# A change to a kernel

A Trainium2 kernel in Tile. Each change is traced through the code before it is run; then its result is given, and at the end why.

## The inputs

From the reference program:

~~~python
D_MODEL = 1024
BATCH = 1
SEQ = 512
DEPTH = 2
CHUNK = 64
Q_BLOCK = 128
EPS = 1e-6
ROPE_THETA = 10000.0
SB_HEAD_DIM = 64
SB_WIDTH = D_MODEL // 2
SB_HEADS = SB_WIDTH // SB_HEAD_DIM
DF_HEAD_DIM = 64
DF_WIDTH = D_MODEL - SB_WIDTH
DF_HEADS = DF_WIDTH // (2 * DF_HEAD_DIM)
MIX_WIDTH = SB_WIDTH + DF_WIDTH
PROJ_WIDTH = 3 * SB_WIDTH + 3 * DF_WIDTH
D_FF = 4 * D_MODEL
kernel_name = "hybrid_stickbreak_diffattn_sqrelu"
_drawn_inputs = setup_inputs
def setup_inputs(seed: int = 0) -> dict:
    key = jax.random.key(seed)
    ks = jax.random.split(key, 14)
    f32 = jnp.float32
    out_scale = (2.0 * DEPTH) ** -0.5
    x = jax.random.normal(ks[0], (BATCH, SEQ, D_MODEL), f32)
    w_in = jax.random.normal(ks[1], (DEPTH, D_MODEL, PROJ_WIDTH), f32) * D_MODEL ** -0.5
    w_o = jax.random.normal(ks[2], (DEPTH, MIX_WIDTH, D_MODEL), f32) * (MIX_WIDTH ** -0.5) * out_scale
    attn_norm = 1.0 + 0.02 * jax.random.normal(ks[3], (DEPTH, D_MODEL), f32)
    subln_norm = 1.0 + 0.02 * jax.random.normal(ks[4], (DEPTH, 2 * DF_HEAD_DIM), f32)
    lam_q1 = 0.1 * jax.random.normal(ks[5], (DEPTH, DF_HEAD_DIM), f32)
    lam_k1 = 0.1 * jax.random.normal(ks[6], (DEPTH, DF_HEAD_DIM), f32)
    lam_q2 = 0.1 * jax.random.normal(ks[7], (DEPTH, DF_HEAD_DIM), f32)
    lam_k2 = 0.1 * jax.random.normal(ks[8], (DEPTH, DF_HEAD_DIM), f32)
    mlp_norm = 1.0 + 0.02 * jax.random.normal(ks[9], (DEPTH, D_MODEL), f32)
    w_ff1 = jax.random.normal(ks[10], (DEPTH, D_MODEL, D_FF), f32) * D_MODEL ** -0.5
    w_ff2 = jax.random.normal(ks[11], (DEPTH, D_FF, D_MODEL), f32) * (D_FF ** -0.5) * out_scale
    final_norm = 1.0 + 0.02 * jax.random.normal(ks[12], (D_MODEL,), f32)
    return {"x": x, "w_in": w_in, "w_o": w_o, "attn_norm": attn_norm,
            "subln_norm": subln_norm, "lam_q1": lam_q1, "lam_k1": lam_k1,
            "lam_q2": lam_q2, "lam_k2": lam_k2, "mlp_norm": mlp_norm,
            "w_ff1": w_ff1, "w_ff2": w_ff2, "final_norm": final_norm}
def setup_inputs(seed=0):
    import zlib
    import numpy as np
    out = dict(_drawn_inputs(seed))
    spreads = {}
    factors = {'attn_norm': 4.3, 'subln_norm': 8.0, 'mlp_norm': 3.566, 'final_norm': 2.888}
    for name, (base, spread) in spreads.items():
        noise = np.random.default_rng([zlib.crc32(name.encode()), seed]).standard_normal(out[name].shape)
        drawn = base * np.exp(spread * noise) if base else spread * noise
        out[name] = __import__('jax').numpy.asarray(drawn.astype(out[name].dtype))
    for name, factor in factors.items():
        out[name] = (out[name] * factor).astype(out[name].dtype)
    return out
~~~

## The kernel

This version passes the check below. Parts that the changes do not touch are left out, as marked.

~~~python
import math
from contextlib import ExitStack
import concourse.bass as bass
import concourse.tile as tile
from concourse import mybir
from concourse.masks import make_identity
from concourse._compat import with_exitstack
F32 = mybir.dt.float32
F32R = mybir.dt.float32r
BF16 = mybir.dt.bfloat16
AF = mybir.ActivationFunctionType
ALU = mybir.AluOpType
AX = mybir.AxisListType
PSUM = bass.MemoryType.PSUM
P = 128
S = 512
D = 1024
L = 2
FF = 4096
KC = D // P
FC = FF // P
GROUPS = 4
GP = FC // GROUPS // 2
EPS = 1e-6
SCALE = 0.125
NEG = -1.0e30
MMC = 0.000422
ORDER = ("d0", "d1", "d2", "d3", "s0", "s1", "s2", "s3")
LAG2, LAG3, KSB = 2, 3, 7
MTB = 1
TB = 4
WARM = 10
MAN = ()
_CTX = {}
DLY_R, DLY_D, DLY_S = 3.5, 8.0, 6.0
TAIL, ATT, DENSE, CAP = 6.0, 52.3, 139.9, 0.1
FORMS = ("11", "21", "x1", "22", "x2", "x3", "x4")
SIDE = {"11": 0, "x4": 1, "21": 2, "x3": 3, "x1": 4, "x2": 5, "22": 6}
HOME = {"11": 0, "21": 1, "x1": 0, "22": 2, "x2": 0, "x3": 1, "x4": 0}
CAME = (4, 5, 6, 7, 0, 1, 2, 3)
QUADS = ("11", "12", "22", "21")
HALVES = ("1", "2", "5", "6", "7", "3", "4")
FSLOT = {"11": 1, "21": 3, "x1": 4, "22": 3, "x2": 1, "x3": 0, "x4": 2}
SBQ, SBK, SBV, DFQ, DFK, DFV = (i * 512 for i in range(6))
def _unit_list():
    units = []
    def qk(l, cq, ck, b):
        units.append(("p", l, cq + b * P))
        units.append(("p", l, ck + b * P))
# ... lines 50 to 72 left out
_UNITS = _unit_list()
_AT = {u: i for i, u in enumerate(_UNITS)}
_RING = [i for i, u in enumerate(_UNITS) if u[0] not in "fqz" or u[0] == "z" and u[2] == "4"]
_SLOT = {u: n for n, u in enumerate(_RING)}
_VALS = [(l, c, q) for l in range(L) for c in range(2) for q in QUADS]
_QUAD = [(l, g, q, c) for l in range(L) for g in range(GROUPS) for c in range(GP // 2) for q in QUADS]
class _Weights:
    def __init__(self, nc, dram, rawp, splp):
        self.nc, self.dram, self.rawp = nc, dram, rawp
        self.loaded = self.split = self.used = self.turn = 0
        self.raw, self.tiles, self.home, self.then = {}, {}, {}, {}
        self.depth = 3
        self.free = True
        self.cap = sum(_UNITS[i][1] == 0 for i in _RING)
        self.pools = [splp]
        self.owner = {}
    def load(self, n):
        while self.loaded < min(n, self.cap):
            i = _RING[self.loaded]
            t = self.rawp.tile([P, 1024], F32, tag="raw", name=f"raw{i}")
            self.nc.sync.dma_start(t, self.dram[self.loaded])
            self.raw[i] = t
            self.loaded += 1
    def split_part(self, i, a, b):
# ... lines 97 to 99 left out
        if i not in self.tiles:
# ... lines 101 to 103 left out
            hi = self.pools[k // 2].tile([P, 1024], F32R, tag="whi", name=f"whi{i}")
            lo = self.pools[k // 2].tile([P, 1024], F32R, tag="wlo", name=f"wlo{i}")
# ... lines 106 to 108 left out
        h = nc.scalar.activation(hi[:, a:b], raw[:, a:b], AF.Copy)
        self.last = h, nc.vector.tensor_tensor(
            out=lo[:, a:b], in0=raw[:, a:b], in1=hi[:, a:b].bitcast(F32), op=ALU.subtract)
    def spot(self, i):
        n = 2 * len(self.pools) if _UNITS[i][0] in "fqoz" else 2
        return self.turn % n if self.turn < n else 0
    def do_split(self, n, ahead=None):
        while self.split < min(n, len(_UNITS)):
            i = self.split
            if ahead is not None and i > ahead and self.owner.get(self.spot(i), -1) >= ahead:
                break
            if i in _SLOT:
# ... lines 121 to 127 left out
    def next(self, kind):
        i = self.used
        assert _UNITS[i][0] in kind
        self.used += 1
        if i > 0:
            self.do_split(i + 2 * len(self.pools), i)
        return self.tiles.pop(i)
@with_exitstack
def trunk(ctx, tc, xT, w, wv, w1, w2, gains, gfin, lamv, cos, sin, out):
    nc = tc.nc
    cp = ctx.enter_context(tc.tile_pool(name="cp", bufs=1))
    wraw = ctx.enter_context(tc.tile_pool(name="wraw", bufs=3))
    wspl = ctx.enter_context(tc.tile_pool(name="wspl", bufs=2))
    edge_pool = ctx.enter_context(tc.tile_pool(name="edge", bufs=1, side="right"))
    edge_pool.tile([P, 120], F32, tag="lead2", name="lead2")
    ps = ctx.enter_context(tc.tile_pool(name="ps", bufs=2, space=PSUM))
    banks = {"t": 2, "mm": 2, "s": 3, "o": 1}
    turn = [0]
    def bank(tag, name):
        if tag == "any":
            tag = ("mm", "s", "s", "mm", "s")[turn[0] % 5]
            turn[0] += 1
        return ps.tile([P, 512], F32, tag=tag, name=name, bufs=banks[tag])
    if MAN:
        ctx.enter_context(tc.manual_schedule(engines={getattr(mybir.EngineType, e) for e in MAN}))
    W = _Weights(nc, w, wraw, wspl)
    cp.tile([P, 96], F32, tag="lead", name="lead")
    x = cp.tile([P, KC, S], F32, tag="x", name="x")
    h_hi = cp.tile([P, KC, S], F32R, tag="h_hi", name="h_hi")
    h_lo = cp.tile([P, KC, S], F32R, tag="h_lo", name="h_lo")
    ssq = cp.tile([P, S], F32, tag="ssq", name="ssq")
    rbc = ssq
    cs = cp.tile([P, 2, S], F32, tag="cs", name="cs")
    cos_t, sin_t = cs[:, 0, :], cs[:, 1, :]
    edge = cp.tile([P, S], F32, tag="edge", name="edge")
    ident = edge[:, 384:512]
    lam_sm = cp.tile([P, L, 2], F32, tag="lamsm", name="lam_sm")
    lam_ex = cp.tile([P, L, 2], F32, tag="lamex", name="lam_ex")
    g_all = cp.tile([P, 42], F32, tag="g", name="g_all")
    nc.scalar.dma_start(g_all, gains)
    raws = [wraw.tile([P, 1024], F32, tag="raw", name=f"raw{i}") for i in range(2)]
# ... lines 169 to 173 left out
    W.raw = dict(enumerate(raws))
    W.loaded = 2
    make_identity(nc, ident)
    mhalf = cp.tile([P, 4], F32, tag="mhalf", name="mhalf")
    nc.vector.memset(mhalf, -0.5)
    nc.gpsimd.memset(edge[:, 0:384], 0.0)
    prime = cp.tile([P, 1], F32, tag="prime", name="prime")
    nc.scalar.activation(prime, mhalf[:, 0:1], AF.Exp)
    zeros = edge.bitcast(BF16)
    pw = bank("t", "warm")
    for _ in range(WARM):
        nc.tensor.matmul(pw, zeros[:, 0:128], zeros[:, 128:640], start=True, stop=True)
    def gcol(which, l, c):
        i = {"attn": l * 8, "mlp": 16 + l * 8, "final": 32, "sub": 40 + l}[which] + c
        return g_all[:, i : i + 1]
    nlam = cp.tile([P, L], F32, tag="nlam", name="nlam")
    gsub = cp.tile([P, L], F32, tag="gsub", name="gsub")
    rcol = cp.tile([P, 4], F32, tag="rcol", name="rcol")
    ms = cp.tile([P, 4], F32, tag="ms", name="ms")
    fin = cp.tile([P, 24], F32, tag="fin", name="fin")
    back_col = cp.tile([P, 4], F32, tag="back", name="back_col")
    cp.tile([P, 116], F32, tag="trail", name="trail")
    def split(hi, lo, src):
        nc.scalar.activation(hi, src, AF.Copy)
        nc.vector.tensor_tensor(out=lo, in0=src, in1=hi.bitcast(F32), op=ALU.subtract)
    def make_h(c, g):
        a = nc.scalar.activation(h_hi[:, c, :], x[:, c, :], AF.Copy, scale=g)
        return a, nc.vector.scalar_tensor_tensor(
            out=h_lo[:, c, :], in0=x[:, c, :], scalar=g, in1=h_hi[:, c, :].bitcast(F32),
            op0=ALU.mult, op1=ALU.subtract)
    def add_sq(c, first, sqt, eng=nc.gpsimd):
        if first:
            return nc.scalar.activation(ssq, x[:, c, :], AF.Square), None
        sq = sqt("sq")
        s = nc.scalar.activation(sq, x[:, c, :], AF.Square)
        return s, eng.tensor_tensor(out=ssq, in0=ssq, in1=sq, op=ALU.add)
    def behind(a, b):
        tc.add_manual_dep(a.ins, b.ins.name, mybir.DependencyInfo(
            mybir.DependencyClass.NoSync, mybir.DependencyReason.DATA), reason="order")
    def rms_a(src, inv_n, col, name, floor=None):
        pt = bank("t", "rs_" + name)
        for j in range(4):
            nc.tensor.transpose(pt[:, j * P : (j + 1) * P], src[:, j * P : (j + 1) * P], ident)
        nc.vector.tensor_reduce(out=ms, in_=pt.rearrange("p (j f) -> p j f", j=4), axis=AX.X, op=ALU.add)
        if floor is None:
            nc.vector.tensor_scalar(out=ms, in0=ms, scalar1=inv_n, scalar2=EPS, op0=ALU.mult, op1=ALU.add)
        else:
            nc.vector.scalar_tensor_tensor(out=ms, in0=ms, scalar=inv_n, in1=floor, op0=ALU.mult, op1=ALU.add)
        nc.gpsimd.tensor_tensor(out=col, in0=ms, in1=mhalf, op=ALU.pow)
        return col
    def rms_b(bc, name, col, tag="t"):
        pb = bank(tag, "rb_" + name)
        for j in range(4):
            nc.tensor.transpose(pb[:, j * P : (j + 1) * P], col[:, j : j + 1].to_broadcast([P, P]), ident)
        nc.scalar.copy(bc, pb)
    def three(pt, a, b, first, last, onto=False):
        ah, al = a
        bh, bl = b
        nc.tensor.matmul(pt, ah, bh, start=first, stop=False, skip_group_check=onto)
        nc.tensor.matmul(pt, ah, bl, start=False, stop=False, skip_group_check=onto)
        nc.tensor.matmul(pt, al, bh, start=False, stop=last, skip_group_check=onto)
    def hpair(c):
        return h_hi[:, c, :], h_lo[:, c, :]
    def wpair(u, c, n=P):
        return u[0][:, c * n : (c + 1) * n], u[1][:, c * n : (c + 1) * n]
    def block(name, tag="mm"):
        pt = bank(tag, name)
        u = W.next("px")
        for c in range(KC):
            three(pt, wpair(u, c), hpair(c), c == 0, c == KC - 1)
            yield pt if c == KC - 1 else None
    def constants(a2):
        lam_in = a2.tile([P, L * 4 * 64], F32, tag="t", name="lam_in", bufs=TB)
        nc.sync.dma_start(lam_in, lamv.partition_broadcast(P))
        lam4 = lam_in.rearrange("p (l j d) -> p l j d", l=L, j=4)
        lam_pr = a2.tile([P, L, 2, 128], F32, tag="t", name="lam_pr", bufs=TB)[:, :, :, 0:64]
        for l in range(L):
            for m in range(2):
                nc.vector.tensor_mul(lam_pr[:, l, m, :], lam4[:, l, 2 * m, :], lam4[:, l, 2 * m + 1, :])
                nc.vector.tensor_reduce(out=lam_sm[:, l, m : m + 1], in_=lam_pr[:, l, m, :], axis=AX.X, op=ALU.add)
        nc.scalar.activation(lam_ex.rearrange("p l m -> p (l m)"), lam_sm.rearrange("p l m -> p (l m)"), AF.Exp)
        for l in range(L):
            li = 0.8 - 0.6 * math.exp(-0.3 * l)
            nc.vector.tensor_sub(nlam[:, l : l + 1], lam_ex[:, l, 1:2], lam_ex[:, l, 0:1])
            nc.vector.tensor_scalar_add(nlam[:, l : l + 1], nlam[:, l : l + 1], -li)
            nc.vector.tensor_scalar_mul(gsub[:, l : l + 1], gcol("sub", l, 0), 1.0 - li)
    opened_by = []
    a2 = a3 = md_hi = md_lo = fr = f2 = kept = T_hi = T_lo = F = hxs = right = None
    lo_t, hi_t = slice(0, 256), slice(256, 512)
    MOVES = {"1": (0, hi_t, 0), "2": (4, hi_t, 0), "3": (4, lo_t, 0), "4": (4, hi_t, 1), "5": (0, hi_t, 1),
             "6": (4, lo_t, 1), "7": (0, lo_t, 1)}
    def open_right(nm):
        nonlocal right, fr, f2, kept, T_hi, T_lo, F
        right = ctx.enter_context(ExitStack())
        fr = right.enter_context(tc.tile_pool(name=f"fr{nm}", bufs=1, side="right"))
        f2 = right.enter_context(tc.tile_pool(name=f"f2{nm}", bufs=2, side="right"))
        kept = [[fr.tile([P, 1024], F32, tag=f"q{k}{c}", name=f"q{k}{c}_{nm}") for c in range(2)] for k in range(3)]
        T_hi = fr.tile([P, KC, S], F32R, tag="T_hi", name=f"T_hi{nm}")
        T_lo = fr.tile([P, KC, S], F32R, tag="T_lo", name=f"T_lo{nm}")
        F = [fr.tile([P, 1024], F32, tag=f"F{n}", name=f"F{n}{nm}") for n in range(4)]
        W.pools.append(f2)
    def mover(q, cc):
        k, t, which = MOVES[q]
        a, b = ((h_hi, h_lo), (T_hi, T_lo))[which]
        return a[:, k + cc, t], b[:, k + cc, t]
    def t_part(k, t):
        split(T_hi[:, 4 * k : 4 * k + 4, t], T_lo[:, 4 * k : 4 * k + 4, t], hxs[k][:, :, t])
    def opening(n, eng=nc.vector):
        b12, b11, b22, b21 = (hxs[k][:, :, t] for k in range(2) for t in (lo_t, hi_t))
        if n == 0:
            nc.vector.tensor_sub(b11, b11, b12)
            t_part(0, hi_t)
        elif n == 1:
            nc.vector.tensor_sub(b21, b22, b21)
            nc.vector.tensor_sub(b12, b22, b12)
            nc.vector.scalar_tensor_tensor(
                out=b22, in0=b22, scalar=-1.0, in1=b11, op0=ALU.mult, op1=ALU.subtract)
            t_part(1, lo_t)
        elif n == 2:
            t_part(0, lo_t)
        elif n == 3:
            eng.tensor_add(b21, b21, b11)
            t_part(1, hi_t)
    def paced(d):
        if not W.free:
            tc.add_manual_dep(d.ins, W.last[1].ins.name, mybir.DependencyInfo(
                mybir.DependencyClass.Sync, mybir.DependencyReason.DATA), reason="turn")
    def quadv(l, q, c):
        return wv[(2 * l + c) * len(QUADS) + QUADS.index(q)]
    def fill_v(l, what, c):
        t = kept["xyz".index(what)][c]
        for q in {"y": "17", "z": "2", "x": "563"}[what]:
            W.raw[_AT[("z", l, q, c)]] = t
        paced(nc.sync.dma_start(t, quadv(l, {"y": "11", "z": "12", "x": "21"}[what], c)))
        if what == "x":
            nc.gpsimd.dma_start(t, quadv(l, "22", c), accum_op=ALU.add)
    def sum_v(l, what, c):
        t, by = kept[0][c], kept["xyz".index(what)][c]
        nc.gpsimd.tensor_tensor(out=t, in0=t, in1=by, op=ALU.add)
        if what == "y":
            nc.gpsimd.dma_start(by, quadv(l, "21", c), accum_op=ALU.add)
    def after(unit, fn, *args):
        W.then.setdefault(_AT[unit], []).append(lambda: fn(*args))
    for l in range(L):
        for c in range(2):
            after(("z", l, "5", c), sum_v, l, "y", c)
            after(("z", l, "6", c), sum_v, l, "z", c)
    for l in range(L):
        last = l == L - 1
        with ExitStack() as actx:
            upper = ExitStack()
            ap_ = actx.enter_context(tc.tile_pool(name=f"at{l}", bufs=1))
            vs = ap_.tile([P, 4, 8, P], F32R, tag="vs", name=f"vs{l}")
            vd_hi = ap_.tile([P, 4, 512], F32R, tag="vdh", name=f"vdh{l}")
            vd_lo = ap_.tile([P, 4, 512], F32R, tag="vdl", name=f"vdl{l}")
            ms_hi, ms_lo = vd_hi, vd_lo
            hxs = [ap_.tile([P, 4, S], F32, tag=t, name=f"hv{l}{t}") for t in ("mdh", "mdl")]
            if l == 0:
                open_right("v")
                for what in "yz":
                    for c in range(2):
                        fill_v(0, what, c)
                for c in range(2):
                    fill_v(0, "x", c)
                W.load(5)
                nc.sync.dma_start(cos_t, cos)
                nc.sync.dma_start(sin_t, sin)
            def tt(name):
                return a2.tile([P, S], F32, tag="t", name=name, bufs=TB)
            def parts(name):
                return a2.tile([P, 2, 2, S], F32R, tag="hl", name=name)
            def open_upper():
                nonlocal a2, a3, md_hi, md_lo
                right.close()
                W.pools.pop()
                a2 = upper.enter_context(tc.tile_pool(name=f"a2{l}", bufs=2, side="right"))
                a3 = upper.enter_context(tc.tile_pool(name=f"a3{l}", bufs=2, side="right"))
                md_hi = ap_.tile([P, 4, S], F32R, tag="mdh", name=f"mdh{l}")
                md_lo = ap_.tile([P, 4, S], F32R, tag="mdl", name=f"mdl{l}")
                if l == 0:
                    constants(a2)
            def form(c):
                return nc.gpsimd.tensor_scalar_mul(hxs[c // 4][:, c % 4, :], x[:, c, :], gcol("attn", l, c))
            if l == 0:
                for c in range(KC):
                    if c % 2 == 0:
                        for i in range(2):
                            W.split_part(i, c * P, (c + 2) * P)
                    opened = make_h(c, gcol("attn", 0, c))
                W.split = 2
                def spare(name):
                    n = turn[0] = turn[0] + 1
                    return F[2 + n // 2 % 2][:, 512 * (n % 2) : 512 * (n % 2) + 512]
                formed = [form(c) for c in range(KC)]
                squares = [add_sq(c, c == 0, spare) for c in range(KC)]
                behind(squares[0][0], opened[0])
                for a, b in zip(squares[1:], squares):
                    behind(a[0], b[0])
                behind(squares[1][1], formed[-1])
            else:
                for c in CAME:
                    form(c)
            def values():
                sums = {}
                sums["c", 0] = bank("s", f"v2{l}0")
                tags = iter(("s", "s", "o", "s", "o"))
                for q in HALVES:
                    opening({"1": 0, "2": 1, "5": 2, "7": 3}.get(q), nc.gpsimd)
                    us = [W.next("z") for c in range(2)]
                    spot = {"2": "c", "5": "b", "3": "b"}.get(q, "a")
                    k, t, which = MOVES[q]
                    hi, lo = ((h_hi, h_lo), (T_hi, T_lo))[which]
                    for r in range(2):
                        if q in "125" and (spot, r) != ("c", 0):
                            sums[spot, r] = bank(next(tags), f"v{q}{l}{r}")
                        pt = sums[spot, r]
                        hs = slice(t.start + r * P, t.start + r * P + P)
                        for c in range(4):
                            three(pt, (hi[:, k + c, hs], lo[:, k + c, hs]), wpair(us[c // 2], c % 2, 512),
                                  q in "125" and c == 0, c == 3, q not in "125")
                            yield 3 * 0.216
                        part(q, r, pt, sums)
                        if (q, r) == ("1", 0):
                            rms_a(ssq, 1.0 / D, rcol, f"a{l}")
                            nc.gpsimd.tensor_scalar_mul(back_col, rcol, -1.0)
                        if (q, r) == ("5", 0):
                            rms_b(rbc, f"a{l}", rcol)
                            nc.vector.tensor_mul(cos_t, cos_t, rbc)
                            nc.vector.tensor_mul(sin_t, sin_t, rbc)
            def part(q, r, pt, sums):
                def f(n):
                    return F[n][:, 512 * r : 512 * r + 512]
                if q == "1":
                    nc.scalar.copy(f(1), pt)
                elif q == "2":
                    nc.vector.tensor_add(f(1), f(1), pt)
                    keep_v(True, 2 + r, f(1))
                elif q == "6":
                    nc.scalar.copy(f(0), pt)
                elif q == "7":
                    nc.scalar.copy(f(2), pt)
                    nc.vector.tensor_add(f(2), f(2), sums["b", r])
                    keep_v(False, r, f(2))
                elif q == "3":
                    nc.vector.tensor_add(f(0), f(0), pt)
                    keep_v(True, r, f(0))
                elif q == "4":
                    keep_v(False, 2 + r, pt)
            def keep_v(first, tb, src):
                if first:
                    hi, lo = vd_hi[:, tb, :], vd_lo[:, tb, :]
                    r = rcol[:, tb : tb + 1]
                else:
                    hi, lo = (vs[:, tb, :, a : a + 64] for a in (0, 64))
                    src = src.rearrange("p (h e) -> p h e", h=8)
                    r = back_col[:, tb : tb + 1]
                nc.scalar.activation(hi, src, AF.Copy, scale=r)
                nc.vector.scalar_tensor_tensor(
                    out=lo, in0=src, scalar=r, in1=hi.bitcast(F32), op0=ALU.mult, op1=ALU.subtract)
            stacks = {}
            turned = {}
            dgs = {}
            heads = {}
            tops = {}
            ends = {}
            later = []
            def defer(delay, fn):
                later.append((clock[0] + delay, fn))
                later.sort(key=lambda e: e[0])
            def stack_tiles(kind, b, which):
                nm = f"{l}{kind}{b}{which}"
                out = [a2.tile([P, 2, S], F32R, tag="st" + which, name="st" + nm)]
                if which == "k":
                    out.append(a2.tile([P, 2, S], F32R, tag="kl", name="kl" + nm))
                stacks[(kind, b, which)] = out
                return out
            def move(dst, src):
                nc.sync.dma_start(dst.bitcast(F32), src.bitcast(F32))
            def evict_s(pt, kind, b, which):
                nm = f"{l}{kind}{b}{which}"
                t = tt("t" + nm)
                nc.vector.scalar_tensor_tensor(
                    out=t, in0=pt, scalar=SCALE if which == "q" else 1.0, in1=rbc, op0=ALU.mult, op1=ALU.mult)
                if which == "q":
                    heads[("hl", b)] = parts("hl" + nm)
                hl = heads[("hl", b)][:, :, "qk".index(which), :]
                split(hl[:, 0, :], hl[:, 1, :], t)
# ... lines 461 to 496 left out
            def scores(pt, st, m, i):
                wd = P * (i + 1)
                wp = max(wd, 256)
                q = st["q"][0]
                k, kl = st["k"]
                qs = slice(i * P, (i + 1) * P)
                nc.tensor.matmul(pt[:, 0:wp], q[:, m, qs], k[:, m, 0:wp], start=True, stop=False)
                nc.tensor.matmul(pt[:, 0:wp], q[:, m, qs], kl[:, m, 0:wp], start=False, stop=True)
            def s1_sb(u):
                b, m, half = u["b"], u["m"], u["half"]
                st = {w: stacks[("s", b, w)] for w in "qk"}
                u["w"] = []
                for i in (2 * half, 2 * half + 1):
# ... lines 510 to 513 left out
                    keep = a2.tile([P, S], F32, tag="ks", name="keep" + nm, bufs=KSB)
                    sig = a2.tile([P, S], F32, tag="ks", name="sig" + nm, bufs=KSB)
                    C = a3.tile([P, S + 1], F32, tag="C", name="C" + nm)
                    nc.scalar.activation(keep[:, 0:wd], pt[:, 0:wd], AF.Sigmoid, scale=-1.0)
                    ends["sig"] = nc.scalar.activation(sig[:, 0:wd], pt[:, 0:wd], AF.Sigmoid)
                    nc.gpsimd.memset(C[:, wd : wd + 1], 0.0)
                    nc.vector.tensor_tensor_scan(
                        out=C[:, 0:wd][:, ::-1], data0=keep[:, 0:wd][:, ::-1], data1=edge[:, S - wd : S][:, ::-1],
                        initial=0.0, op0=ALU.mult, op1=ALU.add)
                    nc.gpsimd.tensor_mul(sig[:, 0:wd], sig[:, 0:wd], C[:, 1 : wd + 1])
                    u["w"].append(sig)
                    yield max(wd, 256) * 2 * MMC
            def s1_df(u):
# ... lines 527 to 529 left out
                if half == 0:
                    tops[b] = a3.tile([P, 4], F32, tag="top", name=f"top{l}{b}", bufs=3)
                top = tops[b]
                for i in (2 * half, 2 * half + 1):
                    wd = P * (i + 1)
                    nm = f"{l}d{b}{i}"
                    sm = a3.tile([P, 5], F32, tag="sm", name="sm" + nm, bufs=4)
                    sums = (top[:, i : i + 1], sm[:, 2:3])
                    pr = []
                    both = bank("s", f"S{nm}") if wd <= 256 else None
                    for m in range(2):
                        pt = bank("s", f"S{nm}{m}") if both is None else both[:, 256 * m : 256 * m + 256]
                        scores(pt, st, m, i)
                        p = a2.tile([P, S], F32, tag="ks", name=f"p{nm}{m}", bufs=KSB)
                        if both is None:
                            nc.vector.memset(pt[0:64, wd - 64 : wd], NEG)
                            nc.vector.tensor_reduce(
                                out=sm[:, m : m + 1], in_=pt[:, 0:wd], axis=AX.X, op=ALU.max, negate=True)
                        elif m == 1:
                            nc.vector.memset(both.rearrange("p (m k) -> p m k", m=2)[0:64, :, wd - 64 : wd], NEG)
                            nc.vector.tensor_reduce(
                                out=sm[:, 0:2], in_=both.rearrange("p (m k) -> p m k", m=2)[:, :, 0:wd],
                                axis=AX.X, op=ALU.max, negate=True)
                        pr.append((p, pt))
                        if both is None or m == 1:
                            for mm, (pp, ss) in enumerate(pr):
                                if both is None and mm < m:
                                    continue
                                ends["exp"] = nc.scalar.activation(
                                    pp[:, 0:wd], ss[:, 0:wd], AF.Exp, bias=sm[:, mm : mm + 1],
                                    accum_out=sums[mm])
                        if m == 0 and both is None:
                            yield max(wd, 256) * 2 * MMC
                    pr = [pp for pp, _ in pr]
# ... lines 564 to 567 left out
                    nc.vector.scalar_tensor_tensor(
                        out=pr[0][:, 0:wd], in0=pr[1][:, 0:wd], scalar=sm[:, 4:5], in1=pr[0][:, 0:wd],
                        op0=ALU.mult, op1=ALU.add)
                    u["w"].append(pr[0])
                    yield max(wd, 256) * (2 if both is None else 4) * MMC
            def table(fn, last):
                a = nc.scalar.activation(prime, mhalf[:, 0:1], fn)
                behind(a, last)
            def s2(u):
                half = u["half"]
                key = (u["kind"], u["b"], u["m"])
                nm = f"{l}{u['kind']}{u['b']}{u['m']}{half}"
                if half == 0:
                    turned[key] = [a2.tile([P, 1280], F32R, tag=t, name=t + nm) for t in ("zh", "zl")]
# ... lines 582 to 590 left out
            def s3(u):
# ... lines 592 to 597 left out
                def wide(t):
                    return t.rearrange("p (r c) -> p r c", r=2)[:, :, 0:256]
# ... lines 600 to 614 left out
                if kind == "s":
                    if m == 0:
                        heads[("mt", b)] = a2.tile([P, S], F32, tag="mt", name=f"mt{l}{b}", bufs=MTB)
# ... lines 618 to 623 left out
                else:
                    os_ = a2.tile([P, S], F32, tag="mt", name=f"os{l}{b}", bufs=MTB)
# ... lines 626 to 628 left out
                    rc = a3.tile([P, 4], F32, tag="rc", name=f"rc{l}{b}")
# ... lines 630 to 641 left out
            def ok(key):
                return ready.get(key, 1e9) <= clock[0]
            late = []
            def start_norm():
                b, os_, sqo, rc = late[0]
                floor = a3.tile([P, 4], F32, tag="floor", name=f"floor{l}{b}")
                nc.vector.scalar_tensor_tensor(
                    out=floor, in0=tops[b], scalar=EPS, in1=tops[b], op0=ALU.mult, op1=ALU.mult)
                dgs[b] = rms_a(sqo, 1.0 / P, rc, f"d{l}{b}", floor)
                return 0.43
            def finish():
                b, os_, _, _ = late.pop(0)
                rb = tt(f"rb{l}{b}")
                rms_b(rb, f"d{l}{b}", dgs[b], "s")
                nc.gpsimd.tensor_mul(os_, os_, rb)
                split(md_hi[:, b, :], md_lo[:, b, :], os_)
                return 0.43
            def behind_scores(i, stage):
                n = len(units)
                if stage == 1:
                    yield start_norm()
                if 0 <= i - LAG2 < n:
                    yield from s2(units[i - LAG2])
                if stage == 2:
                    yield finish()
                if 0 <= i - LAG3 < n:
                    while not ok(("v" + units[i - LAG3]["kind"], units[i - LAG3]["b"])):
                        yield 0
                    yield from s3(units[i - LAG3])
            def attn():
                n = len(units)
                stage = 0
                for i in range(n + LAG3):
                    stage = stage + 1 if late else 0
                    rest = behind_scores(i, stage)
                    if i < n:
# ... lines 678 to 681 left out
                        for cost in front:
# ... lines 683 to 686 left out
                            while nxt == 0:
                                nxt = next(rest, None)
                                if nxt is not None:
                                    yield nxt
                    yield from rest
                    if stage == 2:
                        stage = 0
            def wo(half):
                for j in range(4):
                    u = W.next("o")
                    for dd in range(2):
# ... lines 698 to 707 left out
                        if half == 0:
# ... lines 709 to 711 left out
                            if db == 3:
                                opening(0)
                        yield 3 * 0.216
            def dense():
                pts = opened_by.pop() if l else None
                if l == 0:
                    us = [W.next("x"), W.next("x")]
# ... lines 719 to 741 left out
            spent = credit = 0.0
            live = True
            for cost in dense():
                done += cost
# ... lines 746 to 749 left out
                while live and credit > 0:
                    c = next(at, None)
                    if c is None:
                        live = False
                    elif c == 0:
# ... lines 755 to 768 left out
            hxs = [ap_.tile([P, 4, S], F32, tag=t, name=f"hx{l}{t}") for t in ("mdh", "mdl")]
            def quad1(g, q, c):
                return w1[((l * GROUPS + g) * GP // 2 + c) * len(QUADS) + QUADS.index(q)]
            def quad(g, q, c):
                return w2[((l * GROUPS + g) * GP // 2 + c) * len(QUADS) + QUADS.index(q)]
            def fill(what, g, c):
                t = homes[(what, c)] if what in "yw" else kept["x.z".index(what)][c]
                for q in {"y": "1", "z": "2", "x": "5", "w": "4"}[what] + {"y": "7", "x": "63"}.get(what, ""):
                    W.raw[_AT[("q", l, g, q, c)]] = t
                paced(nc.sync.dma_start(t, quad1(g, {"y": "11", "z": "12", "x": "21", "w": "22"}[what], c)))
                if what == "x":
                    nc.gpsimd.dma_start(t, quad1(g, "22", c), accum_op=ALU.add)
            def sum1(what, g, c):
                i = _AT[("q", l, g, "5", c)]
                t, by = W.raw[i], W.raw[_AT[("q", l, g, "1" if what == "y" else "2", c)]]
                nc.vector.tensor_add(t, t, by)
                if what == "y":
                    nc.gpsimd.dma_start(by, quad1(g, "21", c), accum_op=ALU.add)
            def fetch(g, form, c):
                t = kept[HOME[form]][c]
                W.raw[_AT[("f", l, g, form, c)]] = t
                paced(nc.sync.dma_start(t, quad(g, form, c)))
            def grow(g, form, q, c, over=None):
                t = kept[HOME[form]][c]
                if over:
                    paced(nc.sync.dma_start(t, quad(g, over, c)))
                else:
                    paced(nc.gpsimd.dma_start(t, quad(g, q, c), accum_op=ALU.add))
                    W.raw[_AT[("f", l, g, form, c)]] = t
            def then(kind, g, form, c, fn, *args):
                W.then.setdefault(_AT[(kind, l, g, form, c)], []).append(lambda: fn(*args))
            def tables():
                if not last:
                    W.cap = len(_RING)
                    W.load(W.loaded + W.depth)
                    nc.sync.dma_start(cos_t, cos)
                    nc.sync.dma_start(sin_t, sin)
                else:
                    for i, t in enumerate((cos_t, sin_t)):
                        nc.sync.dma_start(t, gfin[512 * i : 512 * i + 512].partition_broadcast(P))
                        nc.scalar.activation(t, t, AF.Copy, scale=math.sqrt(D) * (-1.0 if i else 1.0))
            for g in range(GROUPS):
                for c in range(GP // 2):
# ... lines 812 to 825 left out
                    if g + 1 < GROUPS:
                        then("q", g, "7", c, fill, "y", g + 1, c)
                        then("f", g, "x3", c, fill, "z", g + 1, c)
                        then("f", g, "x4", c, fill, "x", g + 1, c)
                    elif not last:
                        then("f", g, "22", c, fill_v, l + 1, "z", c)
                        then("f", g, "x3", c, fill_v, l + 1, "y", c)
                        then("f", g, "x4", c, fill_v, l + 1, "x", c)
                    if g + 1 == GROUPS and c:
                        then("q", g, "4", c, tables)
            W.free = True
            for what in "yzx":
                for c in range(GP // 2):
# ... lines 839 to 841 left out
        with ExitStack() as fctx:
            fp = fctx.enter_context(tc.tile_pool(name=f"ff{l}", bufs=1))
            rolls = fctx.enter_context(tc.tile_pool(name=f"ro{l}", bufs=2))
            Y = fp.tile([P, len(FORMS), 2, 512], F32, tag="Y", name=f"Y{l}")
            y = {f: Y[:, n] for n, f in enumerate(FORMS)}
            F.append(fp.tile([P, 1024], F32, tag="F4", name=f"F4{l}"))
            homes.update({("y", c): wraw.tile([P, 1024], F32, tag="raw", name=f"yw{l}{c}") for c in range(GP // 2)})
            homes["w", 0] = wraw.tile([P, 1024], F32, tag="raw", name=f"ww{l}")
# ... lines 850 to 854 left out
            def tap(q, c, pt):
                def f(n):
                    return F[n][:, 512 * c : 512 * c + 512]
                def bend(n, scale=1.0, src=None):
                    nc.scalar.activation(f(n), f(n) if src is None else src, AF.Relu, scale=scale)
                    nc.scalar.activation(f(n), f(n), AF.Square)
                if q == "1":
# ... lines 862 to 877 left out
            def roll(form):
                nm = f"{form}{l}"
                hi = rolls.tile([P, 1024], F32R, tag="Ah", name="Ah" + nm)
                lo = rolls.tile([P, 1024], F32R, tag="Al", name="Al" + nm)
                split(hi, lo, F[FSLOT[form]])
                rolled[form] = hi, lo
            def less(o, i, j):
                nc.vector.scalar_tensor_tensor(
                    out=F[o], in0=F[i], scalar=-1.0, in1=F[j], op0=ALU.mult, op1=ALU.subtract)
            fresh = set(FORMS)
            home = {(1, 0): "21", (1, 1): "22", (0, 0): "x4", (0, 1): "z" if last else "x1"}
            def place(tb, j):
                return y[home[(tb // 2, j)]][:, tb % 2, :]
            def gather(form, banks_, rs=(0, 1)):
                for r in rs:
                    o = y[form][:, r, :]
                    if form in fresh:
                        nc.scalar.copy(o, banks_[r])
                    else:
                        nc.vector.tensor_add(o, o, banks_[r])
                if 1 in rs:
                    fresh.discard(form)
            def join(to, by):
                nc.vector.tensor_add(y[to], y[to], y[by])
            def merge(to, by):
                nc.gpsimd.dma_start(
                    y[to].rearrange("p a t -> p (a t)"), y[by].rearrange("p a t -> p (a t)"), accum_op=ALU.add)
            def column(tb):
                return r2[:, tb : tb + 1]
            def turned(tb, j):
                pt = bank("t", f"xT{tb}{j}")
                for k in range(4):
                    nc.tensor.transpose(pt[:, k * P : (k + 1) * P], x[:, 4 * j + k, tb * P : (tb + 1) * P], ident)
                return pt
            def settle(tb, j):
                o = place(tb, j)
                if last:
                    nc.vector.scalar_tensor_tensor(
                        out=o, in0=o, scalar=column(tb), in1=turned(tb, j), op0=ALU.mult,
                        op1=ALU.subtract if j else ALU.add)
                else:
                    nc.scalar.activation(o, o, AF.Copy, scale=column(tb))
            def add_to(tb, j, src):
                o = place(tb, j)
                nc.vector.scalar_tensor_tensor(
                    out=o, in0=src, scalar=column(tb), in1=o, op0=ALU.mult, op1=ALU.add)
            def back(c):
                pt = bank("t", f"yT{l}{c}")
                for tb in range(4):
                    nc.tensor.transpose(pt[:, tb * P : (tb + 1) * P], place(tb, c // 4)[:, c % 4 * P : (c % 4 + 1) * P], ident)
                nc.vector.tensor_tensor(
                    out=x[:, c, :], in0=x[:, c, :], in1=pt, op=ALU.add if c < 4 else ALU.subtract)
                return make_h(c, gcol("attn", l + 1, c))
            def square(tb, j):
                nc.scalar.activation(
                    ft(f"junk{tb}{j}"), place(tb, j), AF.Square, accum_out=fin[:, 4 * tb + 4 + j : 4 * tb + 5 + j])
            def root(tb):
                m = [fin[:, 4 * tb + 4 + n : 4 * tb + 5 + n] for n in range(4)]
                nc.vector.tensor_scalar(out=m[2], in0=m[0], scalar1=m[1], scalar2=D * EPS, op0=ALU.add, op1=ALU.add)
                nc.gpsimd.tensor_tensor(out=m[3], in0=m[2], in1=mhalf[:, 0:1], op=ALU.pow)
            def weigh(tb, j, eng=nc.vector):
                o = place(tb, j)
                eng.tensor_mul(o, o, (cos_t, sin_t)[j])
            def store(tb, j, weighed):
                o = place(tb, j)
                r = fin[:, 4 * tb + 7 : 4 * tb + 8]
                if weighed:
                    nc.scalar.activation(o, o, AF.Copy, scale=r)
                else:
                    nc.vector.scalar_tensor_tensor(
                        out=o, in0=o, scalar=r, in1=(cos_t, sin_t)[j], op0=ALU.mult, op1=ALU.mult)
                nc.sync.dma_start(out[tb, :, 512 * j : 512 * j + 512], o)
            def ft(name):
                n = turn[0] = turn[0] + 1
                return F[3 + n // 2 % 2][:, 512 * (n % 2) : 512 * (n % 2) + 512]
            r2 = fin[:, 0:4]
            for g in range(GROUPS):
                end = g == GROUPS - 1
                kinds = iter(("s", "s", "s", "mm", "mm", "o"))
                for q in HALVES:
                    for c in range(GP // 2):
                        if g == 0:
                            opening({("1", 0): 1, ("2", 0): 2, ("2", 1): 3}.get((q, c)))
                        u = W.next("q")
                        spot = {"1": "a", "2": "c", "5": "b", "3": "b"}.get(q, "a")
                        if q in "125":
                            sums[(spot, c)] = bank(next(kinds), f"f{q}{l}{g}{c}")
# ... lines 965 to 970 left out
                        if (g, q, c) == (1, "1", 0):
# ... lines 972 to 974 left out
                            nc.vector.tensor_reduce(
                                out=r2, in_=ptr.rearrange("p (j f) -> p j f", j=4), axis=AX.X, op=ALU.add)
                            nc.vector.tensor_scalar(
                                out=r2, in0=r2, scalar1=1.0 / D, scalar2=EPS, op0=ALU.mult, op1=ALU.add)
                            nc.vector.reciprocal(r2, r2)
                        if c:
# ... lines 981 to 991 left out
                for f, form in enumerate(FORMS):
                    to = [bank((("s", "s"), ("s", "mm"), ("mm", "o"))[f % 3][r], f"{form}{l}{g}{r}") for r in range(2)]
                    work = [(c, i, r) for c in range(GP // 2) for i in range(2) for r in range(2)]
                    tail = end and form == "x4"
                    if tail and last:
                        work.sort(key=lambda e: e[2])
                    held = {}
                    for n, (c, i, r) in enumerate(work):
# ... lines 1000 to 1007 left out
                        if end and form == "x2" and n in (1, 3):
                            settle(2 + n // 2, 0)
                            if last:
                                square(2 + n // 2, 0)
                        if end and last and form == "x2" and n in (5, 6):
                            nc.scalar.activation(place(n - 5, 1), turned(n - 5, 1), AF.Copy, scale=-1.0)
                            if n == 6:
                                merge("z", "t")
                        if end and last and form == "x3":
                            if n == 1:
                                join("22", "x2")
                            if n in (3, 5):
# ... lines 1020 to 1022 left out
                                weigh(2 + n // 4, 0)
                        if tail and last and n == 3:
                            add_to(0, 0, to[0])
                            square(0, 0)
# ... lines 1027 to 1029 left out
                            for tb in (2, 3):
                                for j in range(2):
                                    store(tb, j, True)
                        if tail and not last and n == 5:
                            for c_ in CAME[:2]:
                                back(c_)
# ... lines 1036 to 1039 left out
                    if g == 0 and f >= 3:
                        for k in range(2 * f - 6, 2 * f - 4):
                            add_sq(k, k == 0, ft, nc.vector)
                    if end and not last and form == "x3":
                        for tb in (0, 1):
                            add_to(tb, 1, to[tb])
# ... lines 1046 to 1052 left out
                    elif form == "22":
                        merge("22", "x1")
                        if last:
                            y["z"], y["t"] = (e.rearrange("p (a t) -> p a t", a=2) for e in kept[2])
                            for tb in (0, 1):
                                nc.scalar.activation(y["t"][:, tb, :], y["x1"][:, tb, :], AF.Copy, scale=column(tb))
                    elif form == "x2":
                        join("x3", "x2")
                        if not last:
                            join("x1", "x3")
                            join("22", "x2")
                            for tb in range(4):
                                settle(tb, 1)
                    elif form == "x3":
                        if last:
                            for tb in (0, 1):
                                add_to(tb, 1, y["x3"][:, tb, :])
                                square(tb, 1)
                        for tb in (0, 1):
                            add_to(tb, 0, y["x3"][:, tb, :])
            if last:
                add_to(1, 0, to[1])
                square(1, 0)
                store(0, 0, False)
                weigh(0, 1)
                store(0, 1, True)
                weigh(1, 1, nc.gpsimd)
                root(1)
                store(1, 0, False)
                store(1, 1, True)
            else:
                us = [W.next("x"), W.next("x")]
# ... lines 1085 to 1095 left out
                squares = [add_sq(c, n == 0, ft) for n, c in enumerate(CAME)]
                behind(squares[0][0], h[0])
                for p, q in zip(squares[1:], squares):
                    behind(p[0], q[0])
                opened_by.append(pts)
        if last:
            right.close()
def _layout(inputs):
# ... lines 1104 to 1138 left out
    inv = (1.0 / (np.float32(10000.0) ** (np.arange(0, 64, 2, dtype=np.float32) / np.float32(64)))).astype(np.float32)
    ang = (np.arange(S, dtype=np.float32)[None, :] * inv[:, None]).astype(np.float64)
    cs, sn_ = np.cos(ang).astype(np.float32), np.sin(ang).astype(np.float32)
    return {
# ... lines 1143 to 1153 left out
def kernel(**inputs):
# ... lines 1155 to 1162 left out
    for name, a in laid.items():
        arrays[f"in_{name}"] = a
        args.append(nc.dram_tensor(f"in_{name}", a.shape, _mybir.dt.from_np(a.dtype), kind="ExternalInput").ap())
    args.append(nc.dram_tensor("out_xT", (4, P, D), F32, kind="ExternalOutput").ap())
# ... lines 1167 to 1171 left out
~~~

## The check

Each version is built for the chip and then run in the instruction-level simulator with its race detector on. The run must end, and the outputs must be finite and agree with the reference within bounds. A version can fail by a data race, a semaphore race, a deadlock, NaN or inf, wrong values, a read of memory that it has not written, or a refusal by the build. The simulator fills memory that was never written with NaN and refuses most reads of bytes that still belong to an earlier tile. Tile gives a tile its slot at its first write; tiles of one tag take their slots in the order in which the code first writes them, while other ready work may be reordered; a deadlock over slots is found when the kernel is built.

## Change 1, to the kernel above

~~~diff
--- before.py
+++ after.py
@@ -278,13 +278,17 @@
         return a[:, k + cc, t], b[:, k + cc, t]
     def t_part(k, t):
         split(T_hi[:, 4 * k : 4 * k + 4, t], T_lo[:, 4 * k : 4 * k + 4, t], hxs[k][:, :, t])
-    def opening(n, eng=nc.vector):
+    lead = []
+    def opening(n, eng=nc.vector, pin=None):
         b12, b11, b22, b21 = (hxs[k][:, :, t] for k in range(2) for t in (lo_t, hi_t))
         if n == 0:
-            nc.vector.tensor_sub(b11, b11, b12)
+            lead[:] = [nc.vector.tensor_sub(b11, b11, b12)]
+            if pin:
+                behind(lead[0], pin)
             t_part(0, hi_t)
         elif n == 1:
-            nc.vector.tensor_sub(b21, b22, b21)
+            a = nc.vector.tensor_sub(b21, b22, b21)
+            behind(a, lead[0])
             nc.vector.tensor_sub(b12, b22, b12)
             nc.vector.scalar_tensor_tensor(
                 out=b22, in0=b22, scalar=-1.0, in1=b11, op0=ALU.mult, op1=ALU.subtract)
@@ -292,7 +296,9 @@
         elif n == 2:
             t_part(0, lo_t)
         elif n == 3:
-            eng.tensor_add(b21, b21, b11)
+            a = eng.tensor_add(b21, b21, b11)
+            if pin:
+                behind(a, pin)
             t_part(1, hi_t)
     def paced(d):
         if not W.free:
@@ -306,7 +312,7 @@
             W.raw[_AT[("z", l, q, c)]] = t
         paced(nc.sync.dma_start(t, quadv(l, {"y": "11", "z": "12", "x": "21"}[what], c)))
         if what == "x":
-            nc.gpsimd.dma_start(t, quadv(l, "22", c), accum_op=ALU.add)
+            W.sent = nc.gpsimd.dma_start(t, quadv(l, "22", c), accum_op=ALU.add)
     def sum_v(l, what, c):
         t, by = kept[0][c], kept["xyz".index(what)][c]
         nc.gpsimd.tensor_tensor(out=t, in0=t, in1=by, op=ALU.add)
@@ -378,7 +384,8 @@
                 sums["c", 0] = bank("s", f"v2{l}0")
                 tags = iter(("s", "s", "o", "s", "o"))
                 for q in HALVES:
-                    opening({"1": 0, "2": 1, "5": 2, "7": 3}.get(q), nc.gpsimd)
+                    opening({"1": 0, "2": 1, "5": 2, "7": 3}.get(q), nc.gpsimd,
+                            {"1": W.last[1], "7": W.sent}.get(q))
                     us = [W.next("z") for c in range(2)]
                     spot = {"2": "c", "5": "b", "3": "b"}.get(q, "a")
                     k, t, which = MOVES[q]
@@ -393,10 +400,10 @@
                                   q in "125" and c == 0, c == 3, q not in "125")
                             yield 3 * 0.216
                         part(q, r, pt, sums)
-                        if (q, r) == ("1", 0):
+                        if (q, r) == ("5", 1):
                             rms_a(ssq, 1.0 / D, rcol, f"a{l}")
                             nc.gpsimd.tensor_scalar_mul(back_col, rcol, -1.0)
-                        if (q, r) == ("5", 0):
+                        if (q, r) == ("6", 1):
                             rms_b(rbc, f"a{l}", rcol)
                             nc.vector.tensor_mul(cos_t, cos_t, rbc)
                             nc.vector.tensor_mul(sin_t, sin_t, rbc)
~~~

### Trace

**1. The hunks in order.**
- (a) `opening` gains `pin` and a list `lead`. The n == 0 `tensor_sub` goes into `lead` and takes an optional NoSync edge. The buffer is `hxs`.
- (b) In n == 1 the first `tensor_sub` gets an edge behind `lead[0]`.
- (c) In n == 3 the `tensor_add` gets an optional edge behind `pin`.
- (d) `fill_v` stores its accumulating DMA in `W.sent`.
- (e) `values` passes `W.last[1]` for "1" and `W.sent` for "7".
- (f) `rms_a(ssq, ..., rcol, ...)` and the `back_col` multiply move from after ("1", 0) to after ("5", 1). They touch a "t" bank, `ms`, `rcol` and `back_col`.
- (g) `rms_b` and the two `tensor_mul` on `cos_t` and `sin_t` move from ("5", 0) to ("6", 1). They touch a "t" bank and `rbc`, which is `ssq`.

**2. Hunk (a): is the name `behind` available, and which way does the edge point?** `behind(a, b)` calls `add_manual_dep(a.ins, b.ins.name, ...)`, and the passing code uses `behind(squares[0][0], opened[0])` to put the square after `opened[0]`. So the first argument is ordered after the second. `behind` is defined in `trunk` above `opening`. With `pin=W.last[1]`, the new edge puts the vector `tensor_sub` behind a vector `tensor_tensor` (the `lo` of a split) traced earlier. Both are VectorE and the edge points backwards in trace order, so a cycle with later work is not likely.

**3. Hunk (b): is `lead` filled before n == 1 runs?** In `values`, "1" calls n == 0 and "2" calls n == 1, so `lead` holds one instruction by then. In the feed-forward, `opening(0)` is called in `wo` at `db == 3`, and `opening(1)` comes in the group loop at ("1", 0). `wo` is partly left out, but its call `opening(0)` is printed. `lead[:] =` replaces the content of the list in place, so no `nonlocal` is needed. The n == 1 subtraction touches b21 and b22, and the lead subtraction is an earlier VectorE instruction. This is order only, and nothing goes wrong there.

**4. Hunks (c), (d), (e): does `W.sent` exist when the dict is built?** The dict `{"1": W.last[1], "7": W.sent}` is evaluated for every q, the first included. In layer 0, `fill_v(0, "x", c)` runs for c = 0, 1 before `values` is even defined, so `W.sent` is the c = 1 DMA. `W.last` is set in `split_part`, which layer 0 calls in the `make_h` loop. `split_part` is partly left out, but its `self.last = h, ...` line is printed. For layer 1, `then("f", g, "x4", c, fill_v, l + 1, "x", c)` refreshes `W.sent`, and even without that the attribute would persist. The edge for "7" ties a GpSimd add to a DMA issued from GpSimd earlier in the trace. The DMA waits on the `kept[0]` data and not on b21, so no cycle is visible in the printed lines.

**5. Hunk (f): who reads `rcol`, and when?** The readers in `values` go through `part`:
- q "2": `nc.vector.tensor_add(f(1), f(1), pt)` and then `keep_v(True, 2 + r, f(1))`.
- q "3": `keep_v(True, r, f(0))`.

With `first` true, `keep_v` takes `r = rcol[:, tb : tb + 1]` and uses it in `nc.scalar.activation(hi, src, AF.Copy, scale=r)` and again as `scalar=r` in the `scalar_tensor_tensor`.

The order of `HALVES` is "1", "2", "5", "6", "7", "3", "4". By hand for layer 0:
- q "1", r = 0: `part` copies the bank to f(1). Formerly `rms_a` followed here; now nothing does.
- q "1", r = 1: copy only.
- q "2", r = 0: `keep_v(True, 2, f(1))` reads `rcol[:, 2:3]`.
- q "2", r = 1: reads `rcol[:, 3:4]`.
- q "5", r = 0: `part` has no branch for "5".
- q "5", r = 1: only now does `rms_a` write `rcol`, through `nc.gpsimd.tensor_tensor(out=col, ...)`.

So columns 2 and 3 are read two halves before the write.

**6. Could another line have written `rcol` before that?** The tile is made by `rcol = cp.tile([P, 4], F32, tag="rcol", name="rcol")`, with no memset on the printed lines. `mhalf` and `edge` do have one, and `prime` is written by an activation. Every printed write of `rcol` is the `rms_a` call. The feed-forward statistic goes to `r2 = fin[:, 0:4]`, and the sub-norm writes its own `rc` tile. Before the change the write at ("1", 0) preceded "2" and was the only thing that made the read sound.

**7. Could the scheduler repair the order?** Dependencies come from the access history in code order. A read traced before a write makes the write wait for the read (WAR), never the reverse. So `rms_a`'s result is ordered after the "2" reads on every schedule. Moreover, `rcol` takes its slot at its first write, so in layer 0 the "2" reads name a tile that nothing has written. In layer 1 the bytes hold layer 0's factors, which would be stale and finite, but that comes later.

**8. `back_col` in hunk (f).** It is read with `first` false at q "7" and "4", both after ("5", 1), so those reads follow the write. That part of the move is sound.

**9. Hunk (g): do the moved `rms_b` and table products still precede their users?** `rms_b` reads `rcol` after its new write at ("5", 1). It writes `rbc`, whose bytes are `ssq`, and `rms_a` has already read those through the transposes. `evict_s` uses `rbc`; the place where `values` is drained against `dense` is left out. No new PSUM tag is used: "t" still has two banks and each call takes one.

**10. What the fault produces.** The first bad access is the ScalarE activation of "2", r = 0 in layer 0, with a per-partition scale from unwritten bytes. If it were allowed to run, NaN would enter `vd_hi[:, 2, :]` and reach the output. The read of unwritten memory comes before any such value and is certain on every schedule.

**11. Weighing.** The pinning edges of hunks (a) to (e) close on printed lines. The move of `rms_a` past the "2" half does not. A deadlock or a race is not indicated. The expected failure is a read of `rcol` before anything has written it. NaN is the second way the same fault could be reported, and layer 1's stale factors would only matter later.

Verdict before the run: it reads memory that it has not written, or goes out of bounds (chance of passing: 3 in 100).

### Result

The version read memory that it had not written, or went out of bounds.

~~~text
RuntimeError: Attempt to read data for sbuf tensor rcol_122 (id: 21) accessed memory that's uninitialized
~~~

## Trying a fix

Step 5 found it: `rcol_122` is the tile `rcol`, whose columns 2 and 3 `keep_v` reads at half "2", before `rms_a` writes them after ("5", 1). The repair must put those two reads behind the moved write, so that the later statistic stays.

~~~diff
--- before.py
+++ after.py
@@ -404,4 +404,6 @@
                             rms_a(ssq, 1.0 / D, rcol, f"a{l}")
                             nc.gpsimd.tensor_scalar_mul(back_col, rcol, -1.0)
+                            for k in range(2):
+                                keep_v(True, 2 + k, F[1][:, 512 * k : 512 * k + 512])
                         if (q, r) == ("6", 1):
                             rms_b(rbc, f"a{l}", rcol)
@@ -415,5 +417,4 @@
                 elif q == "2":
                     nc.vector.tensor_add(f(1), f(1), pt)
-                    keep_v(True, 2 + r, f(1))
                 elif q == "6":
                     nc.scalar.copy(f(0), pt)
~~~

Every printed read of `rcol` now follows `rms_a`. `F[1]` holds both sums of half "2" meanwhile: only half "5" comes between, and `part` has no branch for "5". The additions stay at half "2", so their two PSUM banks are still released for half "5", and no tile is added. What remains is a cycle through the pinning edges, or a left-out reader of `rbc` or `vd_hi` between the old and new places; neither looks likely. Chance of passing: 85 in 100.

The patched version passed the check.

The run bears out the cause: with the two `keep_v` calls behind `rms_a` the version passes, in the simulator and not on a chip. The patch cures the fault and keeps every hunk of the change. Both scalings of half "2" now wait for the later statistic. The guesses about left-out readers of `rbc` and `vd_hi` met no trouble. The pinning edges were not tested alone.

## Why change 1 failed

The rule comes from the code and the simulator's check: for most reads, the scale and scalar operands in `keep_v` among them, a tile must be written, in code order, before the first line that reads it. In the passing kernel the call of `rms_a` after ("1", 0) protected these lines, because half "1" comes before "2" in `HALVES`.

By the code a chip would be harmed too: layer 0 would scale by leftover bytes and layer 1 by layer 0's factors (not run).

The trace in hindsight. Step 5 decided it by walking `HALVES` to the first reader; steps 6 and 7 closed the other writers and the scheduler.

One count is false: step 5 says the columns are "read two halves before the write". "5" directly follows "2", so the write comes at the end of the next half, one half later. Step 5 also says that the readers in `values` go through `part`. The `back_col` multiply and `rms_b` read `rcol` there directly, but both come after the write in code order. The conclusion is unaffected.

The result bears out step 10 and settles the alternative that step 11 kept open: the uninitialized read was reported, not NaN. Step 4 leaned partly on the partly left-out `split_part`, and step 9 left the draining of `values` open; the patched version, which keeps those hunks, passed.

To carry over. When the write of a tile moves later in a staged loop, list every reader of that tile by stage, through helper functions too, and check that the first reader still comes after the new write in code order in every layer. For a tile made once, outside the layers, and written in one place, as `rcol` is, a read that comes too early finds nothing written on the first layer; on a later one it finds the stale values of the layer before.
